# A change to a kernel

A Trainium2 kernel in raw Bass. Each change is traced through the code before it is run; then its result is given, and at the end why.

## The inputs

From the reference program:

~~~python
D_MODEL = 1024
BATCH = 1
SEQ = 256
DEPTH = 1
DEC_BATCH = 1
DEC_SEQ = 1024
PAST_LEN = 128
N_META = 16
RWKV_HEADS = 8
RWKV_HEAD_DIM = 64
RWKV_WIDTH = RWKV_HEADS * RWKV_HEAD_DIM
DIFF_HEADS = 4
DIFF_QK_DIM = 64
DIFF_V_DIM = 2 * DIFF_QK_DIM
DIFF_WIDTH = DIFF_HEADS * DIFF_V_DIM
MIX_WIDTH = RWKV_WIDTH + DIFF_WIDTH
DIFF_QK_WIDTH = DIFF_HEADS * 2 * DIFF_QK_DIM
IN_WIDTH = 3 * RWKV_WIDTH + 2 * DIFF_QK_WIDTH + DIFF_WIDTH
DECAY_LORA = 64
AAA_LORA = 64
GATE_LORA = 160
CONV_WIDTH = 3
ROPE_THETA = 500000.0
ROPE_DIMS = DIFF_QK_DIM // 4
D_FF = -(-8 * D_MODEL // (3 * 256)) * 256
Q_BLOCK = 128
NORM_EPS = 1e-6
GN_EPS = 64e-5
DECAY_SCALE = math.exp(-0.5)
kernel_name = "hymba_rwkv7_diffattn_encoder"
~~~

The reference program's inputs, by name, type and shape:

~~~text
x_prompt: float32 [1, 256, 1024]
x_sample: float32 [1, 1024, 1024]
meta_tokens: float32 [16, 1024]
ln1_g: float32 [1, 1024]
w_in: float32 [1, 1024, 3072]
conv_rkv: float32 [1, 3, 1536]
mix_w: float32 [1, 2, 1024]
mix_a: float32 [1, 2, 1024]
mix_g: float32 [1, 1024]
decay_w0: float32 [1, 2, 512]
decay_w1: float32 [1, 2, 1024, 64]
decay_w2: float32 [1, 2, 64, 512]
aaa_a0: float32 [1, 2, 512]
aaa_a1: float32 [1, 2, 1024, 64]
aaa_a2: float32 [1, 2, 64, 512]
gate_g1: float32 [1, 1024, 160]
gate_g2: float32 [1, 160, 512]
k_k: float32 [1, 512]
k_a: float32 [1, 512]
r_k: float32 [1, 8, 64]
lnx_g: float32 [1, 512]
lnx_b: float32 [1, 512]
q_norm_g: float32 [1, 64]
k_norm_g: float32 [1, 64]
diff_lambdas: float32 [1, 4, 64]
subln_g: float32 [1, 128]
w_out: float32 [1, 1024, 1024]
ln2_g: float32 [1, 1024]
w_gate: float32 [1, 1024, 2816]
w_up: float32 [1, 1024, 2816]
w_down: float32 [1, 2816, 1024]
~~~

## The kernel

This version passes the check below. Parts that the changes do not touch are left out, as marked.

~~~python
import math
from contextlib import ExitStack
import numpy as np
import concourse.bass as bass
from concourse import mybir
from concourse.alu_op_type import AluOpType as ALU
F32 = mybir.dt.float32
ACT = mybir.ActivationFunctionType
AX_X = mybir.AxisListType.X
ds = bass.ds
P = 128
D = 1024
META = 16
LEN_A, LEN_B = META + 256, META + 1024
TOK = LEN_A + LEN_B
KT = D // P
NCH = 4
CW = TOK // NCH
CH = 64
CH_A, CH_B = -(-LEN_A // CH), -(-LEN_B // CH)
CHUNKS = CH_A + CH_B
PAD_B = CH_A * CH
PTOK = CHUNKS * CH
PW = PTOK // NCH
TT = -(-TOK // P)
RW = 512
FT = RW // P
HEADS = 4
HD = 64
# ... lines 30 to 33 left out
LAMBDA_INIT = 0.8 - 0.6 * math.exp(-0.3 * 0)
LEVELS = 5
SEQS = ((0, LEN_A, 0), (LEN_A, LEN_B, PAD_B))
VTILES = [(a + t, min(P, ln - t)) for a, ln, _p in SEQS for t in range(0, ln, P)]
assert [n for _t, n in VTILES] == [P] * 2 + [LEN_A % P] + [P] * 8 + [LEN_B % P]
VRUNS = [(0, 2, P), (2, 3, LEN_A % P), (3, 11, P), (11, 12, LEN_B % P)]
PCOLS = {}
_at = 0
for _name, _n in (("ln1_g", 8), ("ln2_g", 8), ("conv", 36), ("mix_w", 16), ("mix_a", 16), ("mix_g", 8),
                  ("decay_w0", 8), ("aaa_a0", 8), ("k_k", 4), ("k_a", 4), ("r_k", 4), ("lnx_g", 4),
                  ("lnx_b", 4), ("q_norm_g", 1), ("k_norm_g", 1), ("subln_g", 1)):
    PCOLS[_name] = _at
    _at += _n
NPAR = _at
def shape_constants():
    row = np.arange(P)
    h, s = row // CH, row % CH
    t = np.arange(CH)
    eye = np.eye(P, dtype=np.float32)
    block = (row[:, None] // HD == row[None, :] // HD).astype(np.float32)
    out = {"ident": eye, "heads": block,
# ... lines 55 to 60 stand in the diff
        same = s[:, None] == t[None, :]
        out[f"incl{d}"] = (before | same).astype(np.float32)
        out[f"strict_bd{d}"] = bd(before)
        out[f"after_bd{d}"] = bd(after)
        lev = lambda z: (s[:, None] // (2 * z) == t[None, :] // (2 * z)) & (s[:, None] // z != t[None, :] // z)
        out[f"pair_bd{d}"] = bd(lev(1) & before)
        out[f"pairT_bd{d}"] = bd((lev(1) & after) | same)
        for n in range(LEVELS):
            out[f"lev{n}_bd{d}"] = bd((lev(2 << n) & before) | same)
    swap = np.zeros((P, P), np.float32)
    for c in range(2):
        for i in range(8):
            swap[c * HD + 8 + i, c * HD + i] = -1.0
            swap[c * HD + i, c * HD + 8 + i] = 1.0
    out["swap"] = swap
    freqs = (np.float32(500000.0) ** (-np.arange(0, 16, 2, dtype=np.float32) / np.float32(16))).astype(np.float32)
    pos = np.concatenate([np.arange(LEN_A), np.arange(LEN_B)]).astype(np.float32)
    ang = (pos[None, :] * freqs[:, None]).astype(np.float32)
    cos, sin = np.ones((P, TOK), np.float32), np.zeros((P, TOK), np.float32)
    for c in range(2):
        for k in range(2):
            r = c * HD + 8 * k
            cos[r:r + 8], sin[r:r + 8] = np.cos(ang), np.sin(ang)
    first = np.ones((P, CHUNKS, CH), np.float32)
    first[:, :, 0] = 0
    keep = np.ones((P, 2, CHUNKS), np.float32)
    keep[:, 0, [CH_A - 1, CHUNKS - 1]] = 0
    keep[:, 1, [0, CH_A]] = 0
    wide = {"cos": cos, "sin": sin, "first": first.reshape(P, PTOK), "keep": keep.reshape(P, 2 * CHUNKS)}
# ... lines 90 to 92 left out
for _name, _a in SMALL.items():
    SCOLS[_name] = (_at, _a.shape[1])
    _at += _a.shape[1]
NSMALL = _at
SMALL_ARRAY = np.concatenate(list(SMALL.values()), axis=1)
SCRATCH_KIND = "Internal"
PRIMED = 2
class Ctx(ExitStack):
# ... lines 101 to 103 left out
    def sb(self, name, shape):
        return self.enter_context(self.nc.sbuf_tensor(f"{self.stage}_{name}", list(shape), F32))
    def ps(self, name, shape=(P, 512)):
        return self.enter_context(self.nc.psum_tensor(f"{self.stage}_{name}", list(shape), F32))
    def sem(self, name):
        self.sems.append(self.nc.alloc_semaphore(name=f"{self.stage}_{name}"))
        return self.sems[-1]
    def reset(self):
        self.nc.clear_and_free_semaphores(self.sems)
        self.nc.all_engine_barrier()
        self.sems = []
    def prime(self, eng):
        for sem in self.sems:
            eng.sem_inc(sem, PRIMED)
class Chain:
    def __init__(self, eng, sem, base=0):
        self.eng, self.sem, self.base, self.n = eng, sem, base, 0
    def __call__(self, ins):
        self.n += 1
        ins.then_inc(self.sem, 1)
        self.eng.wait_ge(self.sem, PRIMED + self.base + self.n)
def wide(ap, axis, shape):
# ... lines 126 to 131 stand in the diff
        sq = c.sb("sq", (P, D))
        xn = c.sb("xn", (P, D))
        ss = c.sb("ss", (P, TT))
        rms = c.sb("rms", (P, TT))
        rstd = c.sb("rstd", (P, TT))
        small = c.sb("ident", (P, P))
        tp = [c.ps("tpa"), c.ps("tpb")]
        loaded, squared, rooted, chain = c.sem("loaded"), c.sem("squared"), c.sem("rooted"), c.sem("chain")
        scaled, turned, taken = c.sem("scaled"), c.sem("turned"), c.sem("taken")
        c.callback(c.reset)
        with nc.Block() as block:
            @block.sync
            def _(sp):
                c.prime(sp)
                sp.dma_start(x[:, :, :], g.x.rearrange("(t p) d -> p t d", p=P)).then_inc(loaded, 16)
                sp.dma_start(small[:, :], g.small[:, 0:P]).then_inc(loaded, 16)
                sp.dma_start(g.par_sb[:, :], g.par).then_inc(loaded, 16)
            @block.scalar
            def _(act):
                act.wait_ge(loaded, PRIMED + 48)
                chained = Chain(act, chain)
                for t in range(TT):
                    chained(nc.scalar.activation(sq[:, :], x[:, t, :], ACT.Square, accum_out=ss[:, t:t + 1]))
                nc.scalar.copy(sq[:, 0:1], ss[:, 0:1]).then_inc(squared, 1)
                act.wait_ge(squared, PRIMED + 2)
                nc.scalar.activation(rms[:, :], rstd[:, :], ACT.Sqrt).then_inc(rooted, 1)
            @block.vector
            def _(dve):
                dve.wait_ge(squared, PRIMED + 1)
                nc.vector.tensor_scalar(rstd[:, :], ss[:, :], 1.0 / D, 1e-6, ALU.mult, ALU.add).then_inc(squared, 1)
                dve.wait_ge(rooted, PRIMED + 1)
                nc.vector.reciprocal(rstd[:, :], rms[:, :]).then_inc(rooted, 1)
                dve.wait_ge(rooted, PRIMED + 2)
                gain = cut(g.par_sb, PCOLS["ln1_g"], KT)
                with dve.Fori(0, TT) as i:
# ... lines 167 to 170 left out
                    for b in range(2):
                        last = nc.vector.tensor_tensor(
                            g.nT[:, 4 * b:4 * b + 4, ds(i * P, P)],
                            tp[b][:, :].rearrange("p (k t) -> p k t", k=4),
                            wide(gain[:, 4 * b:4 * b + 4], 2, (P, 4, P)), ALU.mult)
                    last.then_inc(taken, 1)
            @block.tensor
            def _(pe):
                with pe.Fori(0, TT) as i:
# ... lines 180 to 185 left out
def project(nc, g):
    MT = 3072 // P
    CONV = 3 * FT
    with Ctx(nc, "pj") as c:
        w = [c.sb(f"w{s}", (P, KT, P)) for s in range(2)]
        raw = [c.sb(f"raw{s}", (P, TOK)) for s in range(2)]
        mixed = [c.sb(f"mixed{s}", (P, TOK)) for s in range(2)]
        acc = [[c.ps(f"acc{s}{n}") for n in range(NCH)] for s in range(2)]
# ... lines 194 to 201 left out
        with nc.Block() as block:
            @block.sync
            def _(sp):
# ... lines 205 to 209 left out
                def store(i, s, conv):
# ... lines 211 to 214 left out
                    sp.dma_start(g.proj[ds((2 * i + s) * P, P), :], (mixed if conv else raw)[s][:, :]
# ... lines 216 to 218 left out
                for conv, lo, hi in ((True, 0, CONV // 2), (False, CONV // 2, STEPS - 1)):
                    with sp.Fori(lo, hi) as i:
# ... lines 221 to 228 left out
            def _(pe):
                with pe.Fori(0, STEPS) as i:
                    for s in range(2):
                        pe.wait_ge(w_in[s], PRIMED + 16 * i + 16)
                        for n in range(NCH):
                            pe.wait_ge(copied[s], PRIMED + NCH * i)
                            for k in range(KT):
                                last = nc.tensor.matmul(acc[s][n][:, 0:CW], w[s][:, k, :],
                                                        g.nT[:, k, n * CW:(n + 1) * CW],
# ... lines 238 to 269 left out
def lora_in(nc, g):
    CASES = [("mix_w", 0), ("mix_a", 0), ("mix_w", 1), ("mix_a", 1), ("mix_g", 0)]
    with Ctx(nc, "lo") as c:
# ... lines 273 to 278 left out
        zeroed, stored = c.sem("zeroed"), c.sem("stored")
# ... lines 280 to 283 left out
        with nc.Block() as block:
            @block.sync
            def _(sp):
# ... lines 287 to 289 left out
                sp.wait_ge(zeroed, PRIMED + 2)
# ... lines 291 to 294 left out
            def _(pool):
                for t in (g.hid, hidg):
                    nc.gpsimd.memset(t[:, :, LEN_A:PAD_B], 0.0)
                    nc.gpsimd.memset(t[:, :, PAD_B + LEN_B:PTOK], 0.0).then_inc(zeroed, 1)
            @block.vector
            def _(dve):
                chained = Chain(dve, chain)
                nT = g.nT
                for lo, ln, _p in SEQS:
                    hi = lo + ln
# ... lines 305 to 314 left out
                for m, (mix, d) in enumerate(CASES):
                    with dve.Fori(0, KT // 2) as i:
                        for s in range(2):
                            dve.wait_ge(used[s], PRIMED + m * (KT // 2) + i)
                            nc.vector.scalar_tensor_tensor(
# ... lines 320 to 322 left out
                                op0=ALU.mult, op1=ALU.add).then_inc(mixed_s, 1)
            @block.tensor
            def _(pe):
                pe.wait_ge(loaded, PRIMED + 16)
                for m, (_mix, _d) in enumerate(CASES):
                    lo, wd = cols[m]
# ... lines 329 to 342 left out
            def _(act):
                for m, (_mix, _d) in enumerate(CASES):
# ... lines 345 to 349 left out
                    for dst, ps, rows in parts:
                        for n in range(NCH):
                            lo = n * CW
# ... lines 353 to 358 left out
def prep(nc, g):
    with Ctx(nc, "pr") as c:
        r, k, v = c.sb("r", (P, PTOK)), c.sb("k", (P, PTOK)), c.sb("v", (P, PTOK))
        w2 = c.sb("w2", (HD, 4, P))
        heads = c.sb("heads", (P, P))
# ... lines 364 to 375 left out
        consts, loaded, zeroed = c.sem("consts"), c.sem("loaded"), c.sem("zeroed")
        products = c.sem("products")
        squared, floored, rooted = c.sem("squared"), c.sem("floored"), c.sem("rooted")
# ... lines 379 to 384 left out
        with nc.Block() as block:
            @block.sync
            def _(sp):
                c.prime(sp)
                sp.dma_start(heads[:, :], g.small_of("heads")).then_inc(consts, 16)
                sp.dma_start(first[:, :], g.first).then_inc(consts, 16)
                sp.dma_start(keep[:, :, :], g.keep.rearrange("p (d c) -> p d c", d=2)).then_inc(consts, 16)
                sp.wait_ge(zeroed, PRIMED + 3)
# ... lines 393 to 409 left out
            def _(pool):
                for t in (r, k, v):
                    for a, ln, p in SEQS:
                        last = nc.gpsimd.memset(t[:, p + ln:PAD_B if p == 0 else PTOK], 0.0)
                    last.then_inc(zeroed, 1)
            @block.tensor
            def _(pe):
                pe.wait_ge(consts, PRIMED + 48)
                with pe.Fori(0, FT) as f:
# ... lines 419 to 423 left out
                    pe.wait_ge(squared, PRIMED + f + 1)
# ... lines 425 to 438 left out
            def _(act):
                with act.Fori(0, FT) as f:
                    act.wait_ge(loaded, PRIMED + 112 * f + 112)
                    nc.scalar.activation(q[:, :], k[:, :], ACT.Square, scale=par("k_k", f)).then_inc(squared, 1)
                    for d in range(2):
                        nc.scalar.copy(sx[d][:, :, 4, :], chunked(v)).then_inc(vcopied, 1)
                    act.wait_ge(floored, PRIMED + f + 1)
                    nc.scalar.activation(q[:, :], q[:, :], ACT.Sqrt).then_inc(rooted, 1)
                    split = lambda t: t[:, :].rearrange("p (n t) -> p n t", n=NCH)
# ... lines 448 to 463 left out
            def _(dve):
                dve.wait_ge(consts, PRIMED + 48)
                LINKS = 8
                with dve.Fori(0, FT) as f:
# ... lines 468 to 471 left out
                    dve.wait_ge(rooted, PRIMED + f + 1)
# ... lines 473 to 513 left out
def chunks(nc, g):
    J = 2
    PASSES = FT // J
    LOADS = (0, 3, CHUNKS // 2 + 2, CHUNKS)
    PAIRS = (CHUNKS - 2) // 2
    with Ctx(nc, "ch") as c:
# ... lines 520 to 540 left out
        consts, zeroed, stored = c.sem("consts"), c.sem("zeroed"), c.sem("stored")
        loaded = [c.sem(f"loaded{h}") for h in range(3)]
        two = lambda name: [c.sem(f"{name}{d}") for d in range(2)]
# ... lines 544 to 592 left out
        with nc.Block() as block:
            @block.sync
            def _(sp):
                c.prime(sp)
                sp.dma_start(masks[:, :], g.small).then_inc(consts, 16)
                for p in range(PASSES):
                    for h, (lo, hi) in enumerate(zip(LOADS, LOADS[1:])):
                        for d in range(2):
                            if p:
                                sp.wait_ge(y_ready[d], PRIMED + (p - 1) * CHUNKS + LOADS[h + 1])
                            lo, hi = LOADS[h:h + 2]
                            if d:
                                lo, hi = CHUNKS - hi, CHUNKS - lo
                            for j in range(J):
                                sp.dma_start(sx[d][:, j, lo:hi].rearrange("p c x t -> p (c x t)"),
                                             g.sx[d, p * J + j][:, lo * 5 * CH:hi * 5 * CH]).then_inc(loaded[h], 16)
# ... lines 609 to 614 left out
            def _(pool):
                for d in range(2):
                    for t in (ops[d][0], ops[d][1], sst[d]):
                        nc.gpsimd.memset(t[:], 0.0).then_inc(zeroed, 1)
            @block.scalar
            def _(act):
                copy = nc.scalar.copy
                def stage(d, k, n, slot):
                    act.wait_ge(b_ready[d], PRIMED + k - 1)
                    for h in range(2):
                        rows = slice(h * CH, h * CH + CH)
                        for j in range(J):
                            src = sx[d][rows, j, ds(at(d, n), 1), :, :].rearrange("p a x t -> p (a x) t")
                            last = copy(ops[d][slot][rows, j, :, h, :], src[:, 1:5, :])
                    last.then_inc(staged[d], 1)
                def pre(d, k, n, slot):
# ... lines 631 to 635 left out
                    copy(flat(vbd[d][slot][:, :, :]), psm[d][:, J * P:2 * J * P]).then_inc(v_copied[d], 1)
                def level(d, k, n, slot, w):
                    if w % 2:
# ... lines 639 to 642 left out
                        else:
                            copy(flat(ebd[d][slot][:, :, :]), pse[d][:, 0:J * P]).then_inc(e_copied[d], 1)
                def b_copy(d, k, n, slot):
                    act.wait_ge(b_ready[d], PRIMED + k + 1)
                    copy(flat(bbd[d][:, :, :]), pss[d][:, 0:J * P]).then_inc(b_copied[d], 1)
# ... lines 648 to 656 left out
                act.wait_ge(zeroed, PRIMED + 6)
# ... lines 658 to 663 left out
            def _(pe):
                pe.wait_ge(consts, PRIMED + 16)
# ... lines 666 to 676 left out
                        nc.tensor.transpose(psm[d][:, (J + j) * P:(J + j + 1) * P], v, mask["ident"])
# ... lines 678 to 734 left out
            def _(dve):
# ... lines 736 to 740 left out
                def pre(d, k, n, slot):
# ... lines 742 to 753 left out
                    tt(arT[d][slot][:, :, :, :], ps_a[:, :, :, 0, :],
                       mask[f"incl{d}"].unsqueeze(1).unsqueeze(1).to_broadcast([P, J, 2, CH]), ALU.mult
# ... lines 756 to 764 left out
                def state(d, k, n, slot):
                    dve.wait_ge(y_ready[d], PRIMED + k + 1)
                    tt(snw[d][:, :, :], pair(pss[d][:, 0:J * P]), sst[d][:, :, :], ALU.add
                       ).then_inc(s_read[d], 1)
                    dve.wait_ge(s_read[d], PRIMED + k + 1)
                    tt(sst[d][:, :, :], snw[d][:, :, :],
                       g.etot[:, d, ds(p * J, J), ds(at(d, n), 1)].to_broadcast([P, J, P]), ALU.mult
                       ).then_inc(s_new[d], 1)
                dve.wait_ge(consts, PRIMED + 16)
                dve.wait_ge(zeroed, PRIMED + 6)
                with dve.Fori(0, PASSES) as p:
                    weave(dve, p, (pre, level, nothing, u_copy, state))
def mix_out(nc, g):
    with Ctx(nc, "mo") as c:
        y0, y1, bon = c.sb("y0", (P, PTOK)), c.sb("y1", (P, PTOK)), c.sb("bon", (P, PTOK))
        sq, ya = c.sb("sq", (P, PTOK)), c.sb("ya", (P, PTOK))
        heads = c.sb("heads", (P, P))
        zero = c.sb("zero", (P, KT, TT * P - TOK))
        psa, psb = c.ps("psa", (P, NCH, 512)), c.ps("psb", (P, NCH, 512))
        consts, loaded, stored, chain = c.sem("consts"), c.sem("loaded"), c.sem("stored"), c.sem("chain")
        added, products, squared, gates = c.sem("added"), c.sem("products"), c.sem("squared"), c.sem("gates")
        spread, rooted, done, pads, zeroed = c.sem("spread"), c.sem("rooted"), c.sem("done"), c.sem("pads"), c.sem("zeroed")
        w2f = c.sb("w2f", (P, 2, P))
        hidg = c.sb("hidg", (P, 2, PTOK))
        split = lambda t: t[:, :].rearrange("p (n t) -> p n t", n=NCH)
        par = lambda name, off: g.par_sb[:, ds(PCOLS[name] + off, 1)]
        c.callback(c.reset)
        with nc.Block() as block:
            @block.sync
            def _(sp):
                c.prime(sp)
                sp.dma_start(heads[:, :], g.small_of("heads")).then_inc(consts, 16)
                sp.dma_start(hidg[:, 0, :], g.hidg_dram[:, 0, :]).then_inc(consts, 16)
                sp.dma_start(hidg[0:GL - P, 1, :], g.hidg_dram[0:GL - P, 1, :]).then_inc(consts, 16)
                sp.wait_ge(zeroed, PRIMED + 1)
                sp.dma_start(g.mix[:, TOK:TT * P].rearrange("(k p) t -> p k t", p=P), zero[:, :, :]).then_inc(pads, 16)
                with sp.Fori(0, FT) as f:
                    sp.wait_ge(stored, PRIMED + 32 * f)
                    for n, t in enumerate((y0, y1)):
# ... lines 804 to 813 left out
            def _(pool):
                nc.gpsimd.memset(zero[:], 0.0).then_inc(zeroed, 1)
            @block.tensor
            def _(pe):
                pe.wait_ge(consts, PRIMED + 48)
                with pe.Fori(0, FT) as f:
                    def sums(src, sem, count):
                        pe.wait_ge(sem, PRIMED + count)
                        for n in range(NCH):
                            last = nc.tensor.matmul(psa[:, n, 0:PW], heads[:, :], src[:, n * PW:(n + 1) * PW],
                                                    start=True, stop=True)
                        last.then_inc(products, 1)
                    sums(y0, added, f + 1)
# ... lines 827 to 834 left out
                    sums(sq, squared, f + 1)
            @block.scalar
            def _(act):
                with act.Fori(0, FT) as f:
                    act.wait_ge(chain, PRIMED + 5 * f + 1)
                    nc.scalar.activation(sq[:, :], y1[:, :], ACT.Square).then_inc(squared, 1)
                    act.wait_ge(spread, PRIMED + f + 1)
                    nc.scalar.activation(sq[:, :], sq[:, :], ACT.Sqrt).then_inc(rooted, 1)
            @block.vector
            def _(dve):
                with dve.Fori(0, FT) as f:
                    chained = Chain(dve, chain, f * 5)
                    dve.wait_ge(loaded, PRIMED + 80 * f + 80)
                    nc.vector.tensor_tensor(y0[:, :], y0[:, :], y1[:, :], ALU.add).then_inc(added, 1)
                    dve.wait_ge(products, PRIMED + 2 * f + 1)
                    chained(nc.vector.scalar_tensor_tensor(out=split(y1), in0=psa[:, :, 0:PW], scalar=-1.0 / HD,
                                                           in1=split(y0), op0=ALU.mult, op1=ALU.add))
                    dve.wait_ge(products, PRIMED + 2 * f + 2)
                    nc.vector.tensor_scalar(split(sq), psa[:, :, 0:PW], 1.0 / HD, 64e-5, ALU.mult, ALU.add
                                            ).then_inc(spread, 1)
                    dve.wait_ge(rooted, PRIMED + f + 1)
                    chained(nc.vector.reciprocal(sq[:, :], sq[:, :]))
                    chained(nc.vector.tensor_tensor(y1[:, :], y1[:, :], sq[:, :], ALU.mult))
                    chained(nc.vector.tensor_scalar(y1[:, :], y1[:, :], par("lnx_g", f), par("lnx_b", f),
                                                    ALU.mult, ALU.add))
                    chained(nc.vector.tensor_tensor(y1[:, :], y1[:, :], bon[:, :], ALU.add))
                    dve.wait_ge(gates, PRIMED + f + 1)
                    dve.wait_ge(stored, PRIMED + 32 * f)
                    nc.vector.tensor_tensor(split(ya), psb[:, :, 0:PW], split(y1), ALU.mult).then_inc(done, 1)
# ... lines 864 to 878 stand in the diff
        with nc.Block() as block:
# ... lines 880 to 886 stand in the diff
                with sp.Fori(0, TILES // 2) as i:
                    for s in range(2):
                        sp.wait_ge(normed, PRIMED + 2 * i + s - 1 if s else PRIMED + 2 * i - 1)
                        sp.dma_start(raw[s][:, :], g.proj[ds((3 * FT + 2 * i + s) * P, P), :]).then_inc(loaded[s], 16)
                with sp.Fori(0, HEADS // 2) as i:
                    for s in range(2):
                        if s == 0:
                            sp.wait_ge(normed, PRIMED + TILES)
                        sp.wait_ge(v_turned, PRIMED + 2 * i)
                        sp.dma_start(raw[s][:, :], g.proj[ds((5 * FT + 2 * i + s) * P, P), :]).then_inc(v_loaded[s], 16)
            @block.gpsimd
            def _(pool):
                for x in range(2):
                    nc.gpsimd.memset(g.qx[(1 - x) * HD:(2 - x) * HD, :, x, :], 0.0).then_inc(zeroed, 1)
            @block.scalar
            def _(act):
# ... lines 903 to 915 stand in the diff
                    if which == 0:
                        for x in range(2):
                            rows = slice(x * HD, (x + 1) * HD)
# ... lines 919 to 998 stand in the diff
    v0 = 0
    for a, ln, _p in SEQS:
        pieces = -(-ln // P)
        even = -(-ln // pieces)
        units += [(a + t, min(even, ln - t), a, ln, v0) for t in range(0, ln, even)]
        v0 += pieces
    NU = len(units)
    with Ctx(nc, "at") as c:
        ident = c.sb("ident", (P, P))
        pr = [[c.sb(f"pr{s}{x}", (P, LEN_B)) for x in range(2)] for s in range(2)]
        amT = [c.sb(f"amT{s}", (P, 9, P)) for s in range(2)]
        st = [c.sb(f"st{s}", (P, 2, 8)) for s in range(2)]
        lam = c.sb("lam", (P, 4 * HD))
        lams = c.sb("lams", (P, 4))
        pS = [c.ps("pS0", (P, 3, 512)), c.ps("pS1", (P, 3, 512))]
        pT, pO = c.ps("pT"), c.ps("pO")
        consts, chain, lamb = c.sem("consts"), c.sem("chain"), c.sem("lamb")
        two = lambda name: [c.sem(f"{name}0"), c.sem(f"{name}1")]
        scores, row_max, maxed, exped = two("scores"), two("row_max"), two("maxed"), two("exped")
        diffed, outs, ocopied = c.sem("diffed"), c.sem("outs"), c.sem("ocopied")
# ... lines 1019 to 1022 left out
        scale = HD ** -0.5
        line = lambda t: t[:, :, :].rearrange("p a b -> p (a b)")
        def weave(eng, h, ahead, batch, finish):
            for u in range(NU + 1):
                if u < NU:
                    ahead(h, u, 0)
                if u:
                    batch(h, u - 1, 0)
                if u < NU:
                    ahead(h, u, 1)
# ... lines 1033 to 1036 left out
        with nc.Block() as block:
            @block.sync
            def _(sp):
                c.prime(sp)
                sp.dma_start(ident[:, :], g.small_of("ident")).then_inc(consts, 16)
                sp.dma_start(lam[:, :], g.lambdas.partition_broadcast(P)).then_inc(consts, 16)
            @block.tensor
            def _(pe):
                pe.wait_ge(consts, PRIMED + 32)
                mm = nc.tensor.matmul
                def score(h, u, x):
                    q0, qn, a, ln, v0 = units[u]
                    pe.wait_ge(exped[x], PRIMED + NU * h + u)
                    for lo in range(0, ln, 512):
                        wd = min(512, ln - lo)
                        last = mm(pS[x][0:qn, lo // 512, 0:wd], q_now[:, x, q0:q0 + qn], k_of(h)[:, a + lo:a + lo + wd],
                                  start=True, stop=True)
                    last.then_inc(scores[x], 1)
                def turn(h, u, b):
# ... lines 1056 to 1059 left out
                    for w in range(4 * b, min(4 * b + 4, -(-ln // P))):
                        kn = min(P, ln - w * P)
                        last = nc.tensor.transpose(pT[0:kn, (w % 4) * P:(w % 4) * P + qn],
                                                   pr[u % 2][0][0:qn, w * P:w * P + kn], ident[0:qn, 0:qn])
# ... lines 1064 to 1078 left out
                k_of = lambda h: g.kr[:, ds(h, 1), :].rearrange("p a t -> p (a t)")
                for h in range(HEADS):
                    q_now, v_now = g.qx[:, h], g.vt[:, h]
                    k_of = lambda h: g.kr[:, h]
                    weave(pe, h, score, turn, lambda h, u: times_v(h, u, batches[u] - 1))
            @block.scalar
            def _(act):
                act.wait_ge(lamb, PRIMED + 1)
                nc.scalar.activation(lams[:, 0:2], lams[:, 0:2], ACT.Exp).then_inc(lamb, 1)
                def exp(h, u, x):
                    q0, qn, a, ln, v0 = units[u]
                    act.wait_ge(maxed[x], PRIMED + NU * h + u + 1)
                    nc.scalar.activation(pr[u % 2][x][0:qn, 0:ln], line(pS[x])[0:qn, 0:ln], ACT.Exp,
                                         bias=st[u % 2][0:qn, x, 1:2], scale=scale,
                                         accum_out=st[u % 2][0:qn, x, 2:3]).then_inc(exped[x], 1)
                def out_of(h, u):
                    q0, qn, a, ln, v0 = units[u]
                    act.wait_ge(outs, PRIMED + NU * h + u + 1)
                    nc.scalar.copy(g.oT[:, ds(h, 1), q0:q0 + qn].rearrange("p a t -> p (a t)"), pO[:, 0:qn]
                                   ).then_inc(ocopied, 1)
                with act.Fori(0, HEADS) as h:
                    weave(act, h, exp, lambda h, u, b: None, out_of)
            @block.vector
            def _(dve):
                LINKS = 3 * NU
                dve.wait_ge(consts, PRIMED + 32)
# ... lines 1105 to 1123 left out
                def turn_copy(h, u, b):
# ... lines 1125 to 1127 left out
                    w0, w1 = 4 * b, min(4 * b + 4, -(-ln // P))
                    full = min(w1, ln // P)
# ... lines 1130 to 1137 left out
                with dve.Fori(0, HEADS) as h:
                    chained = Chain(dve, chain, h * LINKS + PRE)
                    def difference(u):
# ... lines 1141 to 1148 left out
                        nc.vector.scalar_tensor_tensor(out=p0, in0=p0, scalar=s[0:qn, 0, 3:4], in1=p1,
                                                       op0=ALU.mult, op1=ALU.add).then_inc(diffed, 1)
# ... lines 1151 to 1159 left out
def attention_out(nc, g):
    with Ctx(nc, "ao") as c:
        sq = [c.sb(f"sq{s}", (P, TOK)) for s in range(2)]
        ones, sg = c.sb("ones", (P, P)), c.sb("sg", (P, 1))
        acc = [c.ps(f"acc{s}", (P, NCH, 512)) for s in range(2)]
        consts, stored, gained = c.sem("consts"), c.sem("stored"), c.sem("gained")
        squared, sums, meaned, rooted, inverted, done = (
            c.sem(n) for n in ("squared", "sums", "meaned", "rooted", "inverted", "done"))
        split = lambda t: t[:, :].rearrange("p (n t) -> p n t", n=NCH)
        with nc.Block() as block:
            @block.sync
            def _(sp):
                c.prime(sp)
                sp.dma_start(ones[:, :], g.small_of("ones")).then_inc(consts, 16)
                for h in range(HEADS):
                    sp.wait_ge(done, PRIMED + h + 1)
                    sp.dma_start(g.mix[RW + h * P:RW + (h + 1) * P, 0:TOK], g.oT[:, h]).then_inc(stored, 16)
                sp.wait_ge(stored, PRIMED + 16 * HEADS)
            @block.scalar
            def _(act):
                for h in range(HEADS):
                    if h >= 2:
                        act.wait_ge(done, PRIMED + h - 1)
                    nc.scalar.activation(sq[h % 2][:, :], g.oT[:, h], ACT.Square).then_inc(squared, 1)
                    if h:
                        act.wait_ge(meaned, PRIMED + h)
                        nc.scalar.activation(sq[(h - 1) % 2][:, :], sq[(h - 1) % 2][:, :], ACT.Sqrt).then_inc(rooted, 1)
                act.wait_ge(meaned, PRIMED + HEADS)
                nc.scalar.activation(sq[(HEADS - 1) % 2][:, :], sq[(HEADS - 1) % 2][:, :], ACT.Sqrt).then_inc(rooted, 1)
            @block.tensor
            def _(pe):
                pe.wait_ge(consts, PRIMED + 16)
                for h in range(HEADS):
                    pe.wait_ge(squared, PRIMED + h + 1)
                    if h >= 2:
                        pe.wait_ge(meaned, PRIMED + h - 1)
# ... lines 1196 to 1198 left out
                    last.then_inc(sums, 1)
            @block.vector
            def _(dve):
# ... lines 1202 to 1204 left out
                for h in range(HEADS):
                    dve.wait_ge(sums, PRIMED + h + 1)
                    nc.vector.tensor_scalar(split(sq[h % 2]), acc[h % 2][:, :, 0:CW], 1.0 / P, 1e-6, ALU.mult, ALU.add
                                            ).then_inc(meaned, 1)
                    dve.wait_ge(rooted, PRIMED + h + 1)
                    nc.vector.reciprocal(sq[h % 2][:, :], sq[h % 2][:, :]).then_inc(inverted, 1)
                    dve.wait_ge(inverted, PRIMED + h + 1)
                    nc.vector.scalar_tensor_tensor(out=g.oT[:, h], in0=g.oT[:, h], scalar=sg[:, 0:1], in1=sq[h % 2][:, :],
                                                   op0=ALU.mult, op1=ALU.mult).then_inc(done, 1)
def out_project(nc, g):
    with Ctx(nc, "op") as c:
        w = c.sb("w", (P, KT, D))
        ident = c.sb("ident", (P, P))
        m = [c.sb(f"m{s}", (P, KT, P)) for s in range(2)]
        x = [c.sb(f"x{s}", (P, D)) for s in range(2)]
        x1, sq, xn = c.sb("sum", (P, D)), c.sb("sq", (P, D)), c.sb("xn", (P, D))
        st = c.sb("st", (P, 4))
# ... lines 1222 to 1226 left out
        added, squared, rooted, scaled = c.sem("added"), c.sem("squared"), c.sem("rooted"), c.sem("scaled")
        chain = [c.sem(f"chain{s}") for s in range(2)]
        turned, taken = c.sem("turned"), c.sem("taken")
        gain = cut(g.par_sb, PCOLS["ln2_g"], KT)
        PAIRS = TT // 2
        c.callback(c.reset)
        with nc.Block() as block:
            @block.sync
            def _(sp):
                c.prime(sp)
                sp.dma_start(w[:, :, :], g.w_out.rearrange("(k p) n -> p k n", p=P)).then_inc(weights, 16)
                sp.dma_start(ident[:, :], g.small_of("ident")).then_inc(weights, 16)
# ... lines 1239 to 1257 left out
                sp.wait_ge(stored, PRIMED + 16 * TT)
# ... lines 1259 to 1284 left out
            def _(act):
                def tile(i, s, t):
                    act.wait_ge(added, PRIMED + t + 1)
                    nc.scalar.activation(sq[:, :], x1[:, :], ACT.Square, accum_out=st[:, 0:1]).then_inc(squared, 1)
                    act.wait_ge(chain[s], PRIMED + 2 * i + 1)
                    nc.scalar.activation(st[:, 2:3], st[:, 1:2], ACT.Sqrt).then_inc(rooted, 1)
# ... lines 1291 to 1295 left out
            def _(dve):
                def tile(i, s, t):
                    chained = Chain(dve, chain[s], 2 * i)
                    dve.wait_ge(products[s], PRIMED + i + 1)
                    dve.wait_ge(stored, PRIMED + 16 * t)
                    nc.vector.tensor_tensor(x1[:, :].rearrange("p (b n) -> p b n", b=2), acc[s][:, :, :],
                                            x[s][:, :].rearrange("p (b n) -> p b n", b=2), ALU.add
                                            ).then_inc(added, 1)
                    dve.wait_ge(squared, PRIMED + t + 1)
                    nc.vector.tensor_scalar(st[:, 1:2], st[:, 0:1], 1.0 / D, 1e-6, ALU.mult, ALU.add
                                            ).then_inc(chain[s], 1)
                    chained.n += 1
                    dve.wait_ge(rooted, PRIMED + t + 1)
                    chained(nc.vector.reciprocal(st[:, 3:4], st[:, 2:3]))
                    dve.wait_ge(turned, PRIMED + t)
                    nc.vector.tensor_scalar(xn[:, :], x1[:, :], st[:, 3:4], None, ALU.mult).then_inc(scaled, 1)
                    dve.wait_ge(turned, PRIMED + t + 1)
                    nc.vector.tensor_tensor(g.nT[:, :, ds(t * P, P)].rearrange("p (b k) t -> p b k t", b=2),
                                            tp[:, :, :].rearrange("p b (k t) -> p b k t", k=4),
                                            gain.rearrange("p (b k) -> p b k", b=2).unsqueeze(3).to_broadcast([P, 2, 4, P]),
                                            ALU.mult).then_inc(taken, 1)
# ... lines 1317 to 1320 left out
def ffn_up(nc, g):
    with Ctx(nc, "fu") as c:
# ... lines 1323 to 1332 left out
        with nc.Block() as block:
# ... lines 1334 to 1343 left out
            def _(pe):
                with pe.Fori(0, STEPS) as i:
                    for s in range(2):
                        pe.wait_ge(loaded[s], PRIMED + 32 * i + 32)
                        m = 2 * i + s
                        for n in range(NCH):
                            pe.wait_ge(done, PRIMED + NCH * m)
                            for ps, w, sem in ((pg, wg, gated), (pu, wu, upped[s])):
# ... lines 1352 to 1365 left out
            def _(dve):
                with dve.Fori(0, STEPS) as i:
                    for s, n in [(s, n) for s in range(2) for n in range(NCH)]:
# ... lines 1369 to 1371 left out
                        nc.vector.tensor_tensor(g.hT[:, ds(m, 1), n * CW:(n + 1) * CW].rearrange("p a t -> p (a t)"),
                                                pu[n][:, 0:CW], gate[:, n * CW:(n + 1) * CW], ALU.mult).then_inc(done, 1)
def ffn_down(nc, g):
    with Ctx(nc, "fd") as c:
# ... lines 1376 to 1378 left out
        ident = c.sb("ident", (P, P))
# ... lines 1380 to 1382 left out
        consts, rows, copied = c.sem("consts"), c.sem("rows"), c.sem("copied")
        turned, added, stored, zeroed = c.sem("turned"), c.sem("added"), c.sem("stored"), c.sem("zeroed")
# ... lines 1385 to 1389 left out
        with nc.Block() as block:
            @block.sync
            def _(sp):
                c.prime(sp)
                sp.dma_start(ident[:, :], g.small_of("ident")).then_inc(consts, 16)
# ... lines 1395 to 1398 left out
                def residual(m):
                    sp.wait_ge(added, PRIMED + m)
                    sp.dma_start(x1[:, :, :], g.x1[:, ds(m * P, P)].rearrange("(t p) n -> p t n", p=P)
                                 ).then_inc(rows, 16)
# ... lines 1403 to 1421 left out
            def _(pe):
                pe.wait_ge(consts, PRIMED + 16)
                pe.wait_ge(zeroed, PRIMED + 1)
# ... lines 1425 to 1441 left out
            def _(act):
                with act.Fori(0, STEPS) as i:
                    for s, n in [(s, n) for s in range(2) for n in range(NCH)]:
                        act.wait_ge(turned, PRIMED + 2 * i + s)
                        act.wait_ge(products[s], PRIMED + NCH * i + n + 1)
                        nc.scalar.copy(yT[:, n * CW:(n + 1) * CW], acc[n][:, 0:CW]).then_inc(copied, 1)
            @block.vector
            def _(dve):
                nc.vector.memset(yT[:, TOK:TT * P], 0.0).then_inc(zeroed, 1)
                with dve.Fori(0, KT) as m:
                    dve.wait_ge(turned, PRIMED + m + 1)
                    dve.wait_ge(rows, PRIMED + 16 * m + 16)
                    dve.wait_ge(stored, PRIMED + 16 * len(PIECES) * m)
                    nc.vector.tensor_tensor(out[:, :, :].rearrange("p t n -> p (t n)"),
                                            tp[:, :, :].rearrange("p b n -> p (b n)")[:, 0:TT * P],
                                            x1[:, :, :].rearrange("p t n -> p (t n)"), ALU.add).then_inc(added, 1)
class Tensors:
# ... lines 1459 to 1472 left out
        self.cos = dram["cos"]
        self.sin = dram["sin"]
        self.first = dram["first"]
        self.keep = dram["keep"]
    def small_of(self, name):
        lo, wd = SCOLS[name]
# ... lines 1479 to 1489 left out
        g.par_sb = whole.sb("par", (P, NPAR))
# ... lines 1491 to 1513 left out
def laid_out(inputs):
# ... lines 1515 to 1519 left out
    rows = [column(a["ln1_g"][0]), column(a["ln2_g"][0])]
# ... lines 1521 to 1553 left out
~~~

## The check

Each version is built for the chip and then run in the instruction-level simulator with its race detector on. The run must end, and the outputs must be finite and agree with the reference within bounds. A version can fail by a data race, a semaphore race, a deadlock, NaN or inf, wrong values, a read of memory that it has not written, or a refusal by the build. The simulator fills memory that was never written with NaN and refuses most reads of bytes that still belong to an earlier tile.

## Change 1, to the kernel above

~~~diff
--- before.py
+++ after.py
@@ -55,6 +55,9 @@
            "ones": np.ones((P, P), np.float32)}
     own = (h[:, None, None] == np.arange(2)[None, :, None])
     bd = lambda m: (own & m[:, None, :]).reshape(P, P).astype(np.float32)
+    out["head_sum"] = block[:, ::HD].copy()
+    out["head_mean"] = out["head_sum"] / HD
+    out["mean"] = np.full((P, 1), 1 / P, np.float32)
     for d in range(2):
         before = s[:, None] < t[None, :] if d == 0 else s[:, None] > t[None, :]
         after = s[:, None] > t[None, :] if d == 0 else s[:, None] < t[None, :]
@@ -126,6 +129,19 @@
     return ap.unsqueeze(axis).to_broadcast(list(shape))
 def cut(t, lo, n):
     return t[:, lo:lo + n]
+def token_sums(nc, out, squares, head):
+    for w in range(TT):
+        last = nc.tensor.matmul(out[:, w * head.shape[1]:(w + 1) * head.shape[1]], squares[:, w * P:(w + 1) * P], head,
+                                start=True, stop=True)
+    return last
+def spread(nc, out, values, ident, tokens):
+    for w in range(-(-tokens // P)):
+        tn = min(P, tokens - w * P)
+        last = nc.tensor.matmul(out[:, w * P:w * P + tn], values[:, w * P:(w + 1) * P], ident[:, 0:tn],
+                                start=True, stop=True)
+    return last
+def by_rows(t, heads):
+    return t.unsqueeze(2).to_broadcast([P, TT * heads, P // heads])
 def norm_in(nc, g):
     with Ctx(nc, "n1") as c:
         x = c.sb("x", (P, TT, D))
@@ -864,15 +880,17 @@
 def attention_in(nc, g):
     with Ctx(nc, "ai") as c:
         two = lambda name: [c.sb(f"{name}{s}", (P, TOK)) for s in range(2)]
-        raw, sq, nrm, rot = two("raw"), two("sq"), two("nrm"), two("rot")
+        raw, nrm, rot = two("raw"), two("nrm"), two("rot")
+        sq = [c.sb(f"sq{s}", (P, TT * P)) for s in range(2)]
+        st = [c.sb(f"st{s}", (P, 2, 2 * TT)) for s in range(2)]
+        rows = [c.sb(f"rows{s}", (P, TT * P)) for s in range(2)]
         cos, sin = c.sb("cos", (P, TOK)), c.sb("sin", (P, TOK))
-        heads, swap, ident = c.sb("heads", (P, P)), c.sb("swap", (P, P)), c.sb("ident", (P, P))
-        psn, psr = c.ps("psn", (P, NCH, 512)), c.ps("psr", (P, NCH, 512))
-        split = lambda t: t[:, :].rearrange("p (n t) -> p n t", n=NCH)
-        squared, sums, meaned, rooted, inverted, normed, rotated, roped, placed = (
-            c.sem(n) for n in ("squared", "sums", "meaned", "rooted", "inverted", "normed", "rotated",
-                               "roped", "placed"))
-        consts, zeroed, cosed, sined = c.sem("consts"), c.sem("zeroed"), c.sem("cosed"), c.sem("sined")
+        heads, swap, ident = c.sb("heads", (P, 2)), c.sb("swap", (P, P)), c.sb("ident", (P, P))
+        psn, psr, psq = c.ps("psn", (P, 3 * 512)), c.ps("psr", (P, 3 * 512)), c.ps("psq")
+        squared, sums, meaned, rooted, inverted, spreads, normed, rotated, roped, placed = (
+            c.sem(n) for n in ("squared", "sums", "meaned", "rooted", "inverted", "spreads", "normed",
+                               "rotated", "roped", "placed"))
+        consts, zeroed, padded, cosed, sined = (c.sem(n) for n in ("consts", "zeroed", "padded", "cosed", "sined"))
         v_turned, v_copied = c.sem("v_turned"), c.sem("v_copied")
         loaded, v_loaded = [[c.sem(f"{n}{s}") for s in range(2)] for n in ("loaded", "v_loaded")]
         TILES = 2 * HEADS
@@ -880,7 +898,7 @@
             @block.sync
             def _(sp):
                 c.prime(sp)
-                for t, name in ((heads, "heads"), (swap, "swap"), (ident, "ident")):
+                for t, name in ((heads, "head_mean"), (swap, "swap"), (ident, "ident")):
                     sp.dma_start(t[:, :], g.small_of(name)).then_inc(consts, 16)
                 sp.dma_start(cos[:, :], g.cos).then_inc(consts, 16)
                 sp.dma_start(sin[:, :], g.sin).then_inc(consts, 16)
@@ -903,13 +921,13 @@
                 def square(i, s):
                     t = 2 * i + s
                     act.wait_ge(loaded[s], PRIMED + 16 * i + 16)
-                    act.wait_ge(inverted, PRIMED + t - 1)
-                    act.wait_ge(normed, PRIMED + t - 1)
-                    nc.scalar.activation(sq[s][:, :], raw[s][:, :], ACT.Square).then_inc(squared, 1)
-                def root(i, s):
-                    t = 2 * i + s
-                    act.wait_ge(meaned, PRIMED + t + 1)
-                    nc.scalar.activation(sq[s][:, :], sq[s][:, :], ACT.Sqrt).then_inc(rooted, 1)
+                    act.wait_ge(sums, PRIMED + t - 1)
+                    nc.scalar.activation(sq[s][:, 0:TOK], raw[s][:, :], ACT.Square).then_inc(squared, 1)
+                def root(t, s):
+                    act.wait_ge(inverted, PRIMED + t + 1)
+                    act.wait_ge(spreads, PRIMED + t - 1)
+                    nc.scalar.activation(rows[s][:, :].rearrange("p (a b) -> p a b", b=HD), by_rows(st[s][:, 1, :], 2),
+                                         ACT.Sqrt).then_inc(rooted, 1)
                 def place(i, s, which):
                     t = 2 * i + s
                     act.wait_ge(roped, PRIMED + t + 1)
@@ -919,80 +937,102 @@
                             last = nc.scalar.copy(g.qx[rows, ds(t, 1), x, :].rearrange("p a t -> p (a t)"),
                                                   rot[s][rows, :])
                         last.then_inc(placed, 1)
+                def tile(i, s, which, ahead=2):
+                    if ahead:
+                        root(2 * i + s + 1, 1 - s)
+                    place(i, s, which)
+                    if ahead == 2:
+                        square(i + 1, s)
                 square(0, 0)
-                for which in range(2):
-                    with act.Fori(which * 2, which * 2 + 2 - which) as i:
+                square(0, 1)
+                root(0, 0)
+                for which, lo, hi in ((0, 0, 2), (1, 2, 3)):
+                    with act.Fori(lo, hi) as i:
                         for s in range(2):
-                            root(i, s)
-                            square(i + s, 1 - s)
-                            place(i, s, which)
-                root(3, 0)
-                square(3, 1)
-                root(3, 1)
+                            tile(i, s, which)
+                tile(3, 0, 1, ahead=1)
+                tile(3, 1, 1, ahead=0)
             @block.tensor
             def _(pe):
                 pe.wait_ge(consts, PRIMED + 80)
-                def over(ps, lhsT, src, sem):
-                    for n in range(NCH):
-                        last = nc.tensor.matmul(ps[:, n, 0:CW], lhsT, src[:, n * CW:(n + 1) * CW], start=True, stop=True)
-                    last.then_inc(sem, 1)
-                with pe.Fori(0, TILES // 2) as i:
+                def sum_up(t, s):
+                    pe.wait_ge(squared, PRIMED + t + 1)
+                    pe.wait_ge(meaned, PRIMED + t)
+                    token_sums(nc, psq, sq[s], heads[:, :]).then_inc(sums, 1)
+                def tile(i, s, ahead=True):
+                    t = 2 * i + s
+                    pe.wait_ge(rooted, PRIMED + t + 1)
+                    pe.wait_ge(normed, PRIMED + t)
+                    spread(nc, psn, rows[s], ident, TOK).then_inc(spreads, 1)
+                    if ahead:
+                        sum_up(t + 1, 1 - s)
+                    pe.wait_ge(normed, PRIMED + t + 1)
+                    pe.wait_ge(sined, PRIMED + t)
+                    for lo in range(0, TOK, 512):
+                        hi = min(lo + 512, TOK)
+                        last = nc.tensor.matmul(psr[:, lo:hi], swap[:, :], nrm[s][:, lo:hi], start=True, stop=True)
+                    last.then_inc(rotated, 1)
+                pe.wait_ge(padded, PRIMED + 2)
+                sum_up(0, 0)
+                with pe.Fori(0, TILES // 2 - 1) as i:
                     for s in range(2):
-                        t = 2 * i + s
-                        pe.wait_ge(squared, PRIMED + t + 1)
-                        pe.wait_ge(meaned, PRIMED + t)
-                        over(psn, heads[:, :], sq[s], sums)
-                        pe.wait_ge(normed, PRIMED + t + 1)
-                        pe.wait_ge(sined, PRIMED + t)
-                        over(psr, swap[:, :], nrm[s], rotated)
+                        tile(i, s)
+                tile(TILES // 2 - 1, 0)
+                tile(TILES // 2 - 1, 1, ahead=False)
                 pe.wait_ge(sined, PRIMED + TILES)
-                pe.wait_ge(meaned, PRIMED + TILES)
+                pe.wait_ge(normed, PRIMED + TILES)
                 with pe.Fori(0, HEADS // 2) as i:
                     for s, ps in enumerate((psn, psr)):
                         pe.wait_ge(v_loaded[s], PRIMED + 16 * i + 16)
                         pe.wait_ge(v_copied, PRIMED + 2 * i + s - 1 if s else PRIMED + 2 * i)
                         for w, (t0, tn) in enumerate(VTILES):
-                            last = nc.tensor.transpose(ps[0:tn, w // 4, (w % 4) * P:(w % 4 + 1) * P],
+                            last = nc.tensor.transpose(ps[0:tn, w * P:(w + 1) * P],
                                                        raw[s][:, t0:t0 + tn], ident[:, :])
                         last.then_inc(v_turned, 1)
             @block.vector
             def _(dve):
+                for s in range(2):
+                    nc.vector.memset(sq[s][:, TOK:TT * P], 0.0).then_inc(padded, 1)
                 dve.wait_ge(consts, PRIMED + 80)
                 dve.wait_ge(zeroed, PRIMED + 2)
-                def mean(t, s):
+                def inverse(t, s):
                     dve.wait_ge(sums, PRIMED + t + 1)
-                    nc.vector.tensor_scalar(split(sq[s]), psn[:, :, 0:CW], 1.0 / HD, 1e-6, ALU.mult, ALU.add
-                                            ).then_inc(meaned, 1)
-                for which, gain in enumerate(("q_norm_g", "k_norm_g")):
-                    with dve.Fori(which * 2, which * 2 + 2) as i:
+                    dve.wait_ge(rooted, PRIMED + t - 1)
+                    nc.vector.tensor_scalar(st[s][:, 0, :], psq[:, 0:2 * TT], 1e-6, None, ALU.add).then_inc(meaned, 1)
+                    dve.wait_ge(meaned, PRIMED + t + 1)
+                    nc.vector.reciprocal(st[s][:, 1, :], st[s][:, 0, :]).then_inc(inverted, 1)
+                def tile(i, s, which, ahead=True):
+                    t = 2 * i + s
+                    dve.wait_ge(spreads, PRIMED + t + 1)
+                    nc.vector.scalar_tensor_tensor(out=nrm[s][:, :], in0=raw[s][:, :],
+                                                   scalar=cut(g.par_sb, PCOLS[("q_norm_g", "k_norm_g")[which]], 1),
+                                                   in1=psn[:, 0:TOK], op0=ALU.mult, op1=ALU.mult).then_inc(normed, 1)
+                    if ahead:
+                        inverse(t + 1, 1 - s)
+                    if which == 0:
+                        dve.wait_ge(placed, PRIMED + t - 1)
+                    dve.wait_ge(rotated, PRIMED + t + 1)
+                    nc.vector.tensor_tensor(rot[s][:, :], psr[:, 0:TOK], sin[:, :], ALU.mult).then_inc(sined, 1)
+                    nc.vector.tensor_tensor(nrm[s][:, :], nrm[s][:, :], cos[:, :], ALU.mult).then_inc(cosed, 1)
+                    dve.wait_ge(sined, PRIMED + t + 1)
+                    dve.wait_ge(cosed, PRIMED + t + 1)
+                    out = (rot[s][:, :] if which == 0 else
+                           g.kr[:, ds(t - HEADS, 1), :].rearrange("p a t -> p (a t)"))
+                    nc.vector.tensor_tensor(out, nrm[s][:, :], rot[s][:, :], ALU.add).then_inc(roped, 1)
+                inverse(0, 0)
+                for which, lo, hi in ((0, 0, 2), (1, 2, 3)):
+                    with dve.Fori(lo, hi) as i:
                         for s in range(2):
-                            t = 2 * i + s
-                            mean(t, s)
-                            dve.wait_ge(rooted, PRIMED + t + 1)
-                            nc.vector.reciprocal(sq[s][:, :], sq[s][:, :]).then_inc(inverted, 1)
-                            dve.wait_ge(inverted, PRIMED + t + 1)
-                            nc.vector.scalar_tensor_tensor(out=nrm[s][:, :], in0=raw[s][:, :],
-                                                           scalar=cut(g.par_sb, PCOLS[gain], 1), in1=sq[s][:, :],
-                                                           op0=ALU.mult, op1=ALU.mult).then_inc(normed, 1)
-                            if which == 0:
-                                dve.wait_ge(placed, PRIMED + t - 1)
-                            dve.wait_ge(rotated, PRIMED + t + 1)
-                            nc.vector.tensor_tensor(split(rot[s]), psr[:, :, 0:CW], split(sin), ALU.mult
-                                                    ).then_inc(sined, 1)
-                            nc.vector.tensor_tensor(nrm[s][:, :], nrm[s][:, :], cos[:, :], ALU.mult
-                                                    ).then_inc(cosed, 1)
-                            dve.wait_ge(sined, PRIMED + t + 1)
-                            dve.wait_ge(cosed, PRIMED + t + 1)
-                            out = (rot[s][:, :] if which == 0 else
-                                   g.kr[:, ds(t - HEADS, 1), :].rearrange("p a t -> p (a t)"))
-                            nc.vector.tensor_tensor(out, nrm[s][:, :], rot[s][:, :], ALU.add).then_inc(roped, 1)
+                            tile(i, s, which)
+                tile(3, 0, 1)
+                tile(3, 1, 1, ahead=False)
                 with dve.Fori(0, HEADS // 2) as i:
                     for s, ps in enumerate((psn, psr)):
                         h = 2 * i + s
                         dve.wait_ge(v_turned, PRIMED + h + 1)
                         for w0, w1, rows in VRUNS:
                             last = nc.vector.tensor_copy(g.vt[0:rows, ds(h, 1), w0:w1, :].rearrange("p a w t -> p (a w t)"),
-                                                         ps[:, :, :].rearrange("p b t -> p (b t)")[0:rows, w0 * P:w1 * P])
+                                                         ps[0:rows, w0 * P:w1 * P])
                         last.then_inc(v_copied, 1)
 def attention(nc, g):
     units = []
~~~

### Trace

**Step 1. Inventory.**
- Hunk 1: `shape_constants` gains `head_sum` (P,2), `head_mean` (P,2) and `mean` (P,1), which adds five columns to the small array.
- Hunk 2: new helpers `token_sums`, `spread` and `by_rows`.
- Hunk 3: `sq` grows to 1408 columns; `st` (P,2,22) and `rows` (P,1408) are new; `heads` is (P,2); PSUM becomes `psn` and `psr` at 1536 columns plus `psq` at 512; semaphores `spreads` and `padded` are new.
- Hunk 4: `heads` is loaded from `head_mean`.
- Hunk 5: ACT `square` and `root`.
- Hunk 6: ACT tail, the PE program, the DVE program, and V transposes and copies on flat PSUM views.

**Step 2. Constants.** `block[:, ::HD]` takes columns 0 and 64, so it is (128,2) float32. Dividing by 64 keeps float32. `ident` is still the first key, so `g.small[:, 0:P]` in `norm_in` still reads the identity. Other users go through `SCOLS`, built from `_a.shape[1]`. Offsets move by 20 bytes, a multiple of 4, so fp32 operands stay aligned. How `SMALL` is split off (lines 90 to 92) is left out. `masks` in `chunks` probably grows 20 bytes; its total cannot be formed.

**Step 3. Space.** TOK = 272 + 1040 = 1312 and TT = 11. The new stage holds six 5248-byte tensors, four of 5632, cos and sin 10496, `st` 352, and 1032 for the constants: 65896 bytes against 54016 before. The `g` tensors live beside it, except `g.par_sb`, are allocated in left-out lines, so no total can be formed. PSUM: 3 + 3 + 1 = 7 of 8 banks.

**Step 4. Are the sums right?** `token_sums` uses `squares[:, w*P:(w+1)*P]` as stationary (channels by tokens) and `head` as moving, so `psq[token, 2w+h]` is the head's mean square. w=10 reads columns 1280 to 1407; 1312 and up come from the DVE memset. Eleven `start=True` matmuls clear bits in one bank, but the Trainium skill's PSUM page says only bits are cleared and the data stays. Nothing accumulates. Padding gives 1/(1e-6), finite.

**Step 5. Does the spread restore the layout?** `rows` viewed as 22 by 64 receives `st[s][:, 1, :]` with a zero inner step: `rows[token, w*128 + h*64 + j]` is the rstd after Sqrt. The matmul gives `psn[m, w*128+n] = rows[n, w*128+m]`, which is the head of channel m for that token. For w=10, tn = 1312 - 1280 = 32 and the moving operand is `ident[:, 0:32]`. Padding rows hold 1000, and times zero they add nothing. Each 128-column write lies in one bank. `psr` slices are 512, 512 and 288, one bank each. The `scalar_tensor_tensor` has one PSUM tensor input, `psn[:, 0:TOK]`; the other is SBUF.

**Step 6. Names.** `rows = slice(...)` is inside `place`, so `root` still sees the outer list. `for w0, w1, rows in VRUNS` makes `rows` local to the DVE body, which uses no outer `rows`. PE does not assign it. `spread` in `mix_out` is a local semaphore there; here the module function is meant.

**Step 7. First trips (values above PRIMED).** ACT: square 0 and square 1 give squared 2. PE: consts 80, padded 2, `sum_up(0,0)` gives sums 1. DVE: `inverse(0,0)` gives meaned 1, inverted 1. ACT root 0 gives rooted 1. PE spread 0 gives spreads 1, then `sum_up(1,1)` needs squared 2 and meaned 1, sums 2. DVE: normed 1, `inverse(1,1)` needs sums 2 and rooted 0, inverted 2. PE: normed 1, rotated 1. DVE: sined, cosed and roped 1. ACT: root 1 (inverted 2, spreads 0), place 0, then square 2 needs loaded[0] at 32, whose DMA waits only for normed 1. No cycle.

**Step 8. Middle trip, t=3.** PE spread 3 needs rooted 4: root 3 runs in ACT's tile 2 and needs inverted 4, from DVE's tile 2. `sum_up(4,0)` needs squared 5: square 4 follows place 2, which needs roped 3, already given. DVE's `inverse(4,0)` needs sums 5 and rooted 3, then placed 2. Place 1 is already reachable.

**Step 9. Last trips.** ACT loops cover squares 2 to 7 (i=0,1,2) and roots 1 to 6; `tile(3,0,1,ahead=1)` does root 7. PE: `tile(3,0)` sums tile 7, and tile 7 has no lookahead. DVE is the same. Each counter ends at 8. PE then waits sined 8 and normed 8, the last readers of `psr` and `psn`.

**Step 10. Buffer reuse.** `sq[s]` at t waits sums t-1. `rows[s]` waits spreads t-1. `st[s]` waits rooted t-1, and root t-2 itself waited for inverted t-1, so both halves are covered. `psq` waits meaned t, `psn` normed t, `psr` sined t. `reciprocal` waits for its own meaned. The raw reload of tile t waits for normed t-1; the square two tiles back precedes that normed through squared, sums and inverted. `nrm[s]` at t overwrites what the add of t-2 read: root t stands after place t-2, which waited for roped t-1, and DVE waits through spreads.

**Step 11. Is `rot` safe at the q to k change?** The `placed` wait exists only for `which == 0`, and ACT now puts root t+1 before place t. At t=4 DVE overwrites `rot[0]`, read by place 2. ACT order is place 2, square 4, root 4; DVE passed spreads 5, hence rooted 5. At t=5, `rot[1]` was read by place 3, and root 5 follows place 3. The root moved ahead of one place only, and reuse distance is two. ScalarE is strict FIFO by the skill's TensorE page, so the later increment covers the earlier copy.

**Step 12. `padded` against priming.** DVE's memsets increment `padded` perhaps before SP's prime of 2. PE's only wait is for 4, the sum of all increments, so no partial set can meet it.

**Step 13. Bank overlap and V.** While DVE reads `psq` for t+1, PE may write `psr`; while DVE reads `psr`, PE may write `psn`. Banks differ, and ACT touches no PSUM here. V transposes reach column 12*128 = 1536, the exact width, and the copies cover the runs written.

**Step 14. Weighing.** No fault was found. The riskiest access is DVE's unguarded write of `rot[s]` at t=4 and t=5, closed by `pe.wait_ge(rooted, PRIMED + t + 1)` with the ACT order. Residual risk lies in the SBUF total and the detector's view of ordering. The forecast is a pass.

Verdict before the run: it passes the check (chance of passing: 86 in 100).

### Result

The version passed the check.

## Why change 1 passed

A near version failed with a data race:

~~~text
RaceCondition: Serialization hazard (Pool instruction with Q7 core 4 writing SBUF partitions 64-79 then Pool instruction with Q7 core 0 writing SBUF partitions 64-79): the earlier instruction is Pool instruction #23 and engine Pool is only synchronized with Pool instructions through #21 when the current instruction issues; two Q7 cores both reading, or both writing, the same 16 SBUF partitions at the same time can corrupt data and hang the Pool engine (seen on trn2 hardware). Make the Pool engine wait for the earlier instruction's completion before it issues the current one.
Earlier instruction:
[cut]
~~~

From that version to this one:

~~~diff
--- before.py
+++ after.py
@@ -916,6 +916,4 @@
             def _(pool):
                 for x in range(2):
-                    nc.gpsimd.memset(sq[x][:, TOK:TT * P], 0.0).then_inc(padded, 1)
-                for x in range(2):
                     nc.gpsimd.memset(g.qx[(1 - x) * HD:(2 - x) * HD, :, x, :], 0.0).then_inc(zeroed, 1)
             @block.scalar
@@ -994,7 +992,8 @@
             @block.vector
             def _(dve):
+                for s in range(2):
+                    nc.vector.memset(sq[s][:, TOK:TT * P], 0.0).then_inc(padded, 1)
                 dve.wait_ge(consts, PRIMED + 80)
                 dve.wait_ge(zeroed, PRIMED + 2)
-                dve.wait_ge(padded, PRIMED + 2)
                 def inverse(t, s):
                     dve.wait_ge(sums, PRIMED + t + 1)
~~~

The easiest place to break was the padding of `sq`. `token_sums` reads columns 1312 to 1407, which `square` never writes. In the passing version VectorE writes them with `nc.vector.memset(sq[s][:, TOK:TT * P], 0.0).then_inc(padded, 1)`, and PE takes `pe.wait_ge(padded, PRIMED + 2)` before `sum_up(0, 0)`. The wait is for 4, namely 2 primed plus two memsets, so no partial count meets it.

The near version issued those memsets from Pool. They start at partition 0, so Q7 core 4 writes partitions 64-79. The next Pool instruction, the `g.qx` memset at `x` = 0, covers partitions 64 to 127 and starts at 64, so there core 0 writes 64-79. No wait stood between them. The message names exactly these cores and partitions. Pool instruction #23 is likely the second pad memset, as its name is cut.

The two memsets touch different tensors; shared partitions under different cores are enough. That rule comes from the message. The Trainium skill's GPSIMD page adds that consecutive Pool instructions are no barrier between the cores.

After the move, Pool's two printed memsets write partitions 64 to 127, then 0 to 63. They share no partition, so they need no wait.

The trace in hindsight. The forecast was right. Steps 7 to 12 decided it, by following the new semaphore chain and the reuse of `sq`, `rows`, `st`, `psn` and `rot`; steps 4 and 12 closed the padding. Step 9 is false in "Each counter ends at 8": `placed` is incremented only under `which == 0`, so it ends at 4 above PRIMED, and `padded` ends at 2. Nothing waits for more. The trace never asked why the padding is on VectorE, so the near version's hazard went unexamined. The build settles the doubt on SBUF space in step 3, which rested on left-out allocations, as did step 2's remark on `masks`. The run reported no race on `rot`. Step 11's use of strict FIFO as completion order on ScalarE is not settled for the chip.

To carry over. When a memset is placed on Pool beside another Pool instruction with a different start partition, map each operand's Q7 cores from its own start; if two cores meet on the same 16 partitions, look for a completion wait between them, even when the tensors differ.
